# A change to a kernel

A Trainium2 kernel in raw Bass. Each change is traced through the code before it is run; then its result is given, and at the end why.

## The inputs

From the reference program:

~~~python
D_MODEL = 1024
BATCH = 1
SEQ = 256
DEPTH = 2
HEAD_DIM = 64
BRANCH_WIDTH = D_MODEL
N_BRANCH = 3
SSM_INNER = BRANCH_WIDTH
SSM_HEAD_DIM = 64
SSM_HEADS = SSM_INNER // SSM_HEAD_DIM
SSM_GROUPS = 4
SSM_HEADS_PER_GROUP = SSM_HEADS // SSM_GROUPS
SSM_STATE = 128
SSM_CONV_DIM = SSM_INNER + 2 * SSM_GROUPS * SSM_STATE
CONV_WIDTH = 4
SSD_CHUNK = 128
SWA_HEADS = BRANCH_WIDTH // HEAD_DIM
SWA_KV_HEADS = 4
SWA_GROUP = SWA_HEADS // SWA_KV_HEADS
SWA_WINDOW = 128
SWA_BLOCK = 128
FOX_HEADS = BRANCH_WIDTH // HEAD_DIM
FOX_BLOCK = 128
ROPE_THETA = 10000.0
NORM_EPS = 1e-6
IN_SIZES = (SSM_CONV_DIM, SSM_INNER, SSM_HEADS,
            SWA_HEADS * HEAD_DIM, SWA_KV_HEADS * HEAD_DIM, SWA_KV_HEADS * HEAD_DIM, BRANCH_WIDTH,
            FOX_HEADS * HEAD_DIM, FOX_HEADS * HEAD_DIM, FOX_HEADS * HEAD_DIM, FOX_HEADS, BRANCH_WIDTH,
            N_BRANCH * D_MODEL)
N_IN = sum(IN_SIZES)
DEPTH_2 = 1
MEM_LEN = 256
SSM_WIDTH = 512
SSM_GROUP = 16
SSM_STATE_2 = 64
def setup_inputs(seed=0):
    out = dict(first_inputs(seed))
    for name, value in second_inputs(seed + 1).items():
        if name != "x":
            out[name + "_2"] = value
    return out
def setup_inputs(seed=0):
    import zlib
    import numpy as np
    out = dict(_drawn_inputs(seed))
    spreads = {}
    factors = {'sinks': 3.731,
     'g_mem_2': 8.0,
     'lam_re_2': 64.0,
     'log_dt_2': 173.504,
     'c_im_2': 28.816,
     'g_q_2': 26.126,
     'g_k_2': 35.378,
     'g_qm_2': 6.594,
     'g_km_2': 7.961,
     'b_group_2': 52.976,
     'b_expert_2': 36.951,
     'lam_im_2': 8.0,
     'b_re_2': 8.0,
     'b_im_2': 8.0,
     'c_re_2': 8.0,
     'w_glu_2': 4.385,
     'g_ffn_2': 6.909}
    for name, (base, spread) in spreads.items():
        noise = np.random.default_rng([zlib.crc32(name.encode()), seed]).standard_normal(out[name].shape)
        drawn = base * np.exp(spread * noise) if base else spread * noise
        out[name] = __import__('jax').numpy.asarray(drawn.astype(out[name].dtype))
    for name, factor in factors.items():
        out[name] = (out[name] * factor).astype(out[name].dtype)
    return out
~~~

## The kernel

This version passes the check below. Parts that the changes do not touch are left out, as marked.

~~~python
from contextlib import ExitStack
from dataclasses import dataclass
import itertools
import numpy as np
import concourse.bass as bass
from concourse import mybir
F32 = mybir.dt.float32
F32R = mybir.dt.float32r
BF16 = mybir.dt.bfloat16
I32 = mybir.dt.int32
ALU = mybir.AluOpType
ACT = mybir.ActivationFunctionType
AX = mybir.AxisListType.X
ADD, SUB, MUL, MAX, MIN = ALU.add, ALU.subtract, ALU.mult, ALU.max, ALU.min
P = 128
D = 1024
S = 256
T = S // P
# ... lines 19 to 27 left out
CH = 512
# ... lines 29 to 39 left out
N_IN2 = GATES2 + 3 * D
SG, SH, SN = 32, 16, 64
ST = SG * SN // P
# ... lines 43 to 50 stand in the diff
SLOT_QUARTERS = SLOTS // 256
LAST_START = [SLOTS - (P // 2 if paired else P) for paired in PAIRED]
UNITS_OF = 12
N_UNITS = UNITS_OF * BLOCKS
RING, LOOK = 8, 6
# ... lines 56 to 82 left out
def braid(main, **sides):
    for side, pieces in BRAID:
        next(sides[side])
        for _ in range(pieces):
# ... lines 87 to 100 left out
class Own:
# ... lines 102 to 104 left out
    def did(self, inst, sem=None, value=None):
        sem = self.sem if sem is None else sem
        if value is None:
            value = self.n.get(sem.name, 0) + 1
        self.n[sem.name] = value
        inst.then_inc(sem, 1)
        self.last = (sem, value)
# ... lines 112 to 152 left out
def build(nc, d, out):
    ctx = ExitStack()
    with ctx:
# ... lines 156 to 159 left out
        def over_tile(name, cols, tile, skip=0, dt=F32R):
            return nc.alloc_sbuf_tensor_at(name, [P, cols], dt, offset=starts[tile] + 4 * skip)
# ... lines 162 to 164 left out
        in_ident, in_consts, in_cols, in_rows, in_mem, in_pos = (sem("in_" + n) for n in ("ident", "consts", "cols", "rows", "mem", "pos"))
# ... lines 166 to 173 left out
        full = [sem(f"full{i}") for i in range(8)]
# ... lines 175 to 188 left out
        in_moe = [sem(f"in_moe{i}") for i in range(6)]
# ... lines 190 to 195 left out
        consts = sb("consts", 1280)
# ... lines 197 to 201 left out
        R = [sb(f"r{i}", T * D) for i in range(11)]
        w_raw = sb("w_raw", 6 * PK * CH)
        w_halves = [(sb(f"w_hi{i}", PK * CH, F32R), sb(f"w_lo{i}", PK * CH, F32R)) for i in range(4)]
        bias_rows = [sb(f"bias{i}", CH) for i in range(2)]
# ... lines 206 to 208 left out
        scratch = [sb(f"scratch{i}", CH) for i in range(4)]
# ... lines 210 to 213 left out
        selmask = sb("selected_mask", T * S, BF16)
        bank_all = ctx.enter_context(nc.psum_tensor("bank", [P, 8 * CH], F32))
        banks = [bank_all[:, i * CH:(i + 1) * CH] for i in range(8)]
        ident, upto, ones_gt = consts[:, 0:128], consts[:, 128:256], consts[:, 256:512]
        ones, above = consts[:, 256:384], consts[:, 384:512]
# ... lines 219 to 274 left out
        def split(tag, src, pair, n_k, ready=None, heads=None, col0=None, whole=False):
            scaled_splits[0] += col0 is not None and not whole
            return Split(tag, src, pair, n_k, ready, heads, col0, scaled_splits[0], whole)
        def cols_of(tag, w, c0, n, dst3, dcol, kind="plain", scale=None, lhs=hT, whole=False):
            got = []
            for o in range(0, n, CH):
                m = min(CH, n - o)
                got.append(Chunk((tag, o // CH), lhs, w[:, c0 + o:c0 + o + m], KD, m, kind,
                                 dst=lambda t, o=o, m=m: dst3[:, t, dcol + o:dcol + o + m], scale=scale, whole=whole))
            return got
        def mix_of(tag, y3, n_k, wg, wp, bias, first, lhs=None, **ready):
            whole = n_k < KD
            yk = lhs if lhs is not None else (y_all[:, 0:n_k, :],) if whole else tuple(a[:, 0:n_k, :] for a in yT)
            hk = (h_all,) if whole else hT
            sp = None if y3 is None else split(tag, y3, yk, n_k, whole=whole, **ready)
            got = []
            for i, n0 in enumerate(range(0, D, CH)):
                got.append(Chunk((tag, "gate", i), hk, wg[:, n0:n0 + CH], KD, CH, "gate", bias=None if bias is None else bias[:, n0:n0 + CH],
                                 split=sp if i == 0 else None, whole=whole))
                got.append(Chunk((tag, "branch", i), yk, wp[:, n0:n0 + CH], n_k, CH, "branch", first=first, needs=sp,
                                 dst=lambda t, n0=n0: m3[:, t, n0:n0 + CH], whole=whole))
            return got
        def out_of(tag, w, ready, whole=False, scale=None):
# ... lines 298 to 329 left out
        for l in range(LAYERS):
# ... lines 331 to 334 left out
            thin = Chunk(("narrow", l), hT, d["w_narrow"][l], KD, NARROW, "turned", dst=scratch[0][0:NARROW, 0:S], pk=KD)
# ... lines 336 to 348 left out
            L.append(e)
# ... lines 350 to 368 left out
        def gate_place(tag):
            if tag == "dsa":
                return lambda n, t: scratch[2 * n + t][:, :]
            tile = R[{"mem": 7, "ssm": 5}[tag]]
            return lambda n, t: tile[:, (2 * n + t) * CH:(2 * n + t + 1) * CH]
        def mix2(i, tag, y3, wup, lhs=None, first=False, **ready):
            yk, place = (y_all[:, 0:4, :],) if lhs is None else lhs, gate_place(tag)
            sp = None if y3 is None else split((tag, 2), y3, yk, 4, whole=True, **ready)
# ... lines 377 to 389 left out
        pieces = []
        def add_pieces(c):
            if c.pk == KD:
                pieces.append((c.src.rearrange("p (k n) -> p k n", k=KD), c.n, KD))
                return
            for k0 in range(0, c.n_k, PK):
                pieces.append((c.src[k0 * P:(k0 + PK) * P, :].rearrange("(k p) n -> p k n", p=P), c.n, PK))
# ... lines 397 to 402 left out
        n_halved = len(pieces)
# ... lines 404 to 406 left out
        def first_unit(x):
            return 0 if x == 0 else UNITS_OF * x - 4
        def units_in(x):
            return 8 if x == 0 else UNITS_OF if x < BLOCKS else 4
        def step_of(u):
            return (0, u) if u < 8 else (1 + (u - 8) // UNITS_OF, (u - 8) % UNITS_OF)
        def whole_unit(u):
            x, i = step_of(u)
            return PAIRED[x - 1] and x > 0 and (i >= 8 or x == BLOCKS)
        halved_units = [u for u in range(N_UNITS) if not whole_unit(u)]
        halved_before = list(itertools.accumulate((not whole_unit(u) for u in range(N_UNITS)), initial=0))
# ... lines 418 to 421 left out
            return hi[:, c:c + D], lo[:, c:c + D]
        def halves_due(u):
# ... lines 424 to 433 stand in the diff
        windows = [tuple(by_k(over_tile(f"window_{n}{i}", KD * P, *window_at[n, i])[:, :], KD) for n in ("hi", "lo")) for i in range(2)]
        def stationary(x):
# ... lines 436 to 447 left out
        slots = over_tile("slots", T * SLOTS, "scratch0")[:, :].rearrange("p (t s) -> p t s", t=T)
        router = by_k(R[1][:, 0:KD * (NGRP + EXP)], KD)
# ... lines 450 to 457 stand in the diff
        position = bias_rows[1][:, 240:244]
        start_f, before, beyond = (bias_rows[1][:, 248 + 36 * i:248 + 36 * i + BLOCKS] for i in range(3))
        key_col, rank_col, count_col, offset_col = (bias_rows[1][0:EXP, 460 + i:461 + i] for i in range(4))
        expert_i = bias_rows[1][:, 464:464 + BLOCKS].bitcast(I32)
        offset_all, count_all = (scratch[2][:, 224 + 36 * i:224 + 36 * i + BLOCKS] for i in range(2))
        order_cols = scratch[2][0:EXP, 0:EXP + 3 * BLOCKS]
        ahead, ahead_count = scratch[2][0:EXP, 160:192], scratch[2][0:EXP, 192:224]
        position_i = bias_rows[1][:, 376:380].bitcast(I32)
        start_i = bias_rows[1][:, 384:384 + BLOCKS].bitcast(I32)
        row_i = bias_rows[1][:, 424:424 + BLOCKS].bitcast(I32)
        unit_row, lane, index_row = consts[:, 1088:1216], consts[:, 1267:1268], consts[:, 1218:1250]
        counting, stacked = consts[:, CH:2 * CH], consts[:, CH:CH + P // 2]
# ... lines 470 to 472 left out
        def halves(n):
            hi, lo = w_halves[n % 4]
            _, cols, k = pieces[n]
            return tuple(a[:, 0:k * cols].rearrange("p (k n) -> p k n", k=k) for a in (hi, lo))
        def raw_of(n):
            c = (n % 6) * PK * CH
            _, cols, k = pieces[n]
            return w_raw[:, c:c + k * cols].rearrange("p (k n) -> p k n", k=k)
        acc, used_at, last_pv = {}, {}, {}
# ... lines 482 to 491 left out
        def tensor_program(e):
# ... lines 493 to 506 left out
            def transposes(key, blocks, width=4, first=0):
                for g, b0 in enumerate(range(0, len(blocks), width), first):
# ... lines 509 to 511 left out
                    done.then_inc(full[b], 1)
            def blocks_of(y3, n_k):
                return [y3[:, t, k * P:(k + 1) * P] for t in range(T) for k in range(n_k)]
            def do_split(s):
                if s.ready is not None and not s.by_columns:
                    e.wait_ge(*s.ready)
                w = width_of(s)
                for g, _, k in groups_of(s):
                    t = g % T if s.by_columns else g * w // s.n_k
                    if s.heads is not None:
# ... lines 522 to 527 left out
            def await_split(s, group=None):
                if group is not None:
                    await_drained(("split", s.tag, group))
                elif s.col0 is None or s.whole:
# ... lines 532 to 549 left out
            def used(n, inst):
                inst.then_inc(w_used, 1)
                n_used[0] += 1
                used_at[n] = (w_used, n_used[0])
            def dense(chunks):
                for c in chunks:
                    if c.split is not None:
                        do_split(c.split)
                    by_columns = c.needs is not None and c.needs.by_columns
                    if c.needs is not None:
                        await_split(c.needs, 1 if by_columns else None)
                    if c.out == "turned":
# ... lines 562 to 565 left out
                        done.then_inc(full[b], 1)
                        used_at[n] = (full[b], acc[(c.name, 0)][1])
                        yield
                        continue
                    if c.whole:
                        mine = []
                        for i in range(T * c.n_k // PK):
# ... lines 573 to 575 left out
                            if t == 0:
                                mine.append(whole_piece())
# ... lines 578 to 583 left out
                            if k0 + PK == c.n_k:
                                done.then_inc(full[b], 1)
                                used_at[n] = (full[b], acc[(c.name, t)][1])
                            elif t == T - 1:
# ... lines 588 to 592 left out
                    if c.bias is not None:
                        slot = n_bias[0] % 2
                        n_bias[0] += 1
                        e.wait_ge(in_bias[slot], 16 * ((n_bias[0] + 1) // 2))
                        for t, (b, bank) in enumerate(got):
                            done = e.matmul(bank[:, 0:c.n], inverse[:, t * P:(t + 1) * P], bias_halves[slot][:, 0:c.n], start=True, stop=False)
                        done.then_inc(bias_used, 1)
                    for k0 in range(0, c.n_k, c.pk):
                        if c.halved is not None and k0 in (0, 4):
# ... lines 602 to 606 left out
                        for t, (b, bank) in enumerate(got):
                            for k in range(PK):
                                kk = k0 + k
                                done = product(bank[:, 0:c.n], tuple(a[:, kk, t * P:(t + 1) * P] for a in c.lhs), (hi[:, k, :], lo[:, k, :]),
                                               kk == 0 and c.bias is None, kk == c.n_k - 1)
                            if ends:
                                done.then_inc(full[b], 1)
                        if ends:
                            used_at[n] = (full[got[1][0]], acc[(c.name, 1)][1])
# ... lines 616 to 618 left out
            def attention(tag, units, heads, dv, keys_of, products, rest, v_of, p_buf, pT_buf):
                per_bank = min(CH // dv, heads)
                filled = {}
                for i in range(len(units) + 2):
                    if i < len(units):
# ... lines 624 to 629 left out
                        for j in range(2):
                            last[j].then_inc(full[got[j][0]], 1)
                    if 1 <= i <= len(units):
# ... lines 633 to 640 left out
                        done.then_inc(full[b], 1)
                    if i >= 2:
# ... lines 643 to 646 left out
                        for j in range(2):
# ... lines 648 to 659 left out
                            if filled[g] == per_bank:
                                done.then_inc(full[b], 1)
                    yield
            def mamba(l):
                for half in range(2):
                    await_drained((((f"xbc{half}", l), 1), 1))
                    transposes(("raw", l, half), blocks_of(xbc[half], KD))
                    if half == 0:
# ... lines 668 to 671 left out
                        done.then_inc(full[b], 1)
# ... lines 673 to 682 left out
                e.matmul(bank[:, 16:32], upto, adt[:, 1, :], start=True, stop=True).then_inc(full[b], 1)
# ... lines 684 to 686 left out
                for g in range(0, GROUPS, 2):
# ... lines 688 to 690 left out
                    done.then_inc(full[b], 1)
                yield
                for t in range(T):
# ... lines 694 to 696 left out
                    done.then_inc(full[b], 1)
                yield
                todo = [(t, g) for t in range(T) for g in range(GROUPS)]
                for n in range(len(todo) + 1):
                    if n < len(todo):
# ... lines 702 to 706 left out
                        done.then_inc(full[b], 1)
                    if n >= 1:
# ... lines 709 to 718 left out
                        done.then_inc(full[b], 1)
# ... lines 720 to 742 left out
            def forget(l):
# ... lines 744 to 751 left out
                done.then_inc(full[b], 1)
# ... lines 753 to 799 left out
            def sparse():
# ... lines 801 to 805 left out
                for t in range(T):
                    for par in range(2):
# ... lines 808 to 811 left out
                        done.then_inc(full[b], 1)
# ... lines 813 to 817 left out
                def masks(h, t, dst):
                    return e.matmul(dst, idbf[:, :], selmask[:, t * S:(t + 1) * S], start=False, stop=True)
# ... lines 820 to 832 left out
            def ssm():
# ... lines 834 to 836 left out
                def inputs(u):
                    k, j2 = divmod(u, 2)
                    e.wait_ge(in_b[k % 2], 32 * (k // 2 + 1))
                    for w in range(2):
# ... lines 841 to 843 left out
                        done.then_inc(full[b], 1)
                def outputs(k):
# ... lines 846 to 852 left out
                    done.then_inc(full[b], 1)
# ... lines 854 to 866 left out
                for k in range(0, 4, 2):
# ... lines 868 to 871 left out
                    done.then_inc(full[b], 1)
# ... lines 873 to 877 left out
            def route_quarter(q):
# ... lines 879 to 885 left out
                if q == 3:
                    done.then_inc(full[b], 1)
# ... lines 888 to 898 left out
            def moe():
                gate_up, down, turned, chosen_banks, misc = Banks([0, 1]), Banks([2, 3]), Banks([4]), Banks([5, 6]), Banks([7])
                route_quarter(2)
                turn_quarter(3)
                route_quarter(3)
# ... lines 904 to 916 stand in the diff
                def select(q, f, ring=chosen_banks):
                    i, half = divmod(f, 2)
# ... lines 919 to 923 left out
                    done.then_inc(full[b], 1)
                def turn_hidden(x):
# ... lines 926 to 938 left out
                    done.then_inc(full[b], 1)
# ... lines 940 to 946 left out
                for x in range(BLOCKS + 1):
                    for i in range(units_in(x)):
                        u = first_unit(x) + i
# ... lines 950 to 959 left out
                        if i == units_in(x) - 4 and x:
                            await_drained(("hid", x - 1))
# ... lines 962 to 968 stand in the diff
                        else:
                            e.wait_ge(m_lo, halved_before[u] + 1)
# ... lines 971 to 980 left out
                            else:
                                k = i % 4
                                for n, (b, bank) in enumerate(got):
                                    done = product(bank[:, :], tuple(a[:, k * P:(k + 1) * P] for a in hid_t[(x - 1) % 2]),
# ... lines 985 to 991 stand in the diff
            for l in range(LAYERS):
                weave(dense(L[l]["first"]), first(l), n_pieces(L[l]["first"]), FIRST, 0)
# ... lines 994 to 1012 left out
        def vector_program(v):
# ... lines 1014 to 1016 left out
            def await_full(key):
                b, n = acc[key]
                v.wait_ge(full[b], n)
# ... lines 1020 to 1025 left out
            def ts(out_, a, s1, s2, op0, op1=None, sem=None, value=None):
                o.did(v.tensor_scalar(out_, a, s1, s2, op0) if op1 is None else v.tensor_scalar(out_, a, s1, s2, op0, op1), sem, value)
            def stt(out_, a, s1, b, op0, op1, sem=None, value=None):
                o.did(v.scalar_tensor_tensor(out_, a, s1, b, op0, op1), sem, value)
            def rsqrt(r, x, scale, tmp, by=None):
                var, guess = (var_made, rs_guess) if by is None else by
                ts(x, x, scale, EPS, MUL, ADD, var)
                v.wait_ge(guess, nx(guess))
                for _ in range(1 if by is None else 2):
# ... lines 1035 to 1053 left out
            def split_half(s, half):
                for j in range(T):
# ... lines 1056 to 1059 left out
                    tt(by_k(scratch[2 + j][:, :], 4), by_k(bank[:, :], 4), bc(small_cols[:, s.col0 + 4 * half:s.col0 + 4 * half + 4], P), MUL, drained[b], n)
                for j in range(T):
                    hi, lo = (a[:, 4 * half:4 * half + 4, j * P:(j + 1) * P] for a in s.pair)
                    v.wait_ge(half_made, nx(half_made))
                    tt(lo, by_k(scratch[2 + j][:, :], 4), hi.bitcast(F32), SUB, split_made)
# ... lines 1065 to 1076 left out
            def do_split(s):
                groups = list(groups_of(s))
                w = width_of(s)
                if s.whole:
                    for g, (dst,), k in groups if s.col0 is not None else ():
# ... lines 1082 to 1084 left out
                if s.col0 is None:
# ... lines 1086 to 1090 left out
                for g in range(len(groups) + 1):
                    if g < len(groups):
# ... lines 1093 to 1096 left out
                        tt(by_k(scratch[2 + g % 2][:, 0:w * P], w), by_k(bank[:, 0:w * P], w), bc(small_cols[:, s.col0 + k:s.col0 + k + w], P), MUL, drained[b], n)
                    if g:
                        hi, lo = groups[g - 1][1]
                        v.wait_ge(half_made, nx(half_made))
                        tt(lo, by_k(scratch[2 + (g - 1) % 2][:, 0:w * P], w), hi.bitcast(F32), SUB, split_made)
            def evict(c, tiles):
                for t in tiles if c.out != "turned" else ():
                    if c.out == "silu":
                        e_t = scratch[n_silu[0] % 2]
# ... lines 1106 to 1109 left out
                    elif c.out == "branch" and c.whole:
# ... lines 1111 to 1119 left out
                    elif c.out == "branch":
                        await_drained(((c.name[0], "gate", c.name[2]), t))
                        b, n, bank = await_full((c.name, t))
                        if c.first:
                            stt(c.dst(t), scratch[2 + t][:, :], 1.0, bank[:, :], ADD, MUL, drained[b], n)
                        else:
                            stt(scratch[2 + t][:, :], scratch[2 + t][:, :], 1.0, bank[:, :], ADD, MUL, drained[b], n)
                            o.prev()
                            tt(c.dst(t), c.dst(t), scratch[2 + t][:, :], ADD, merged_ready)
                    elif c.out == "residual":
# ... lines 1130 to 1135 left out
            def feed(upto):
                while n_fed[0] <= min(upto, n_halved - 1):
# ... lines 1138 to 1173 left out
            def mamba(l):
# ... lines 1175 to 1177 left out
                offset = small_cols[:, col["conv_b"]:col["conv_b"] + 16]
# ... lines 1179 to 1459 left out
            def sparse():
# ... lines 1461 to 1497 left out
                for t in range(T):
# ... lines 1499 to 1529 left out
                    ts(selmask[:, t * S:(t + 1) * S], isc, -1.0, -NEG, ADD, MUL, sel_ready)
# ... lines 1531 to 1627 left out
            def first_of_highest(x, m, top, hot, key):
                order = consts[:, 1056:1056 + m].unsqueeze(1).to_broadcast([P, T, m])
# ... lines 1630 to 1639 left out
            def low_half(n):
                v.wait_ge(m_hi, n + 1)
                hi, lo = unit_halves(n)
                tt(lo, unit_raw(halved_units[n]), hi.bitcast(F32), SUB, m_lo)
# ... lines 1644 to 1647 left out
                tt(gained[:, t, cols], x3[:, t, cols], gain_row[:, cols], MUL, gained_made)
            def bridge():
                yield
# ... lines 1651 to 1656 stand in the diff
                gain_quarter(1)
                yield
                gain_quarter(2)
                yield
            def route():
# ... lines 1662 to 1689 left out
                over_groups(second, h2)
                tt(hot1, hot1, hot2, ADD)
                o.prev()
                over_groups(chosen, h1)
# ... lines 1694 to 1700 stand in the diff
                stt(key, total, 64.0, key, MUL, ADD)
                stt(key_col, total_col, 64.0, lane[0:EXP, :], MUL, ADD)
# ... lines 1703 to 1711 left out
                for i, col in enumerate((lane[0:EXP, :], count_col)):
                    ts(order_cols[:, EXP + i * BLOCKS:EXP + (i + 1) * BLOCKS], block_rank[0:EXP, :], rank_col, col, ALU.is_equal, MUL, order_in)
# ... lines 1714 to 1720 stand in the diff
                o.prev()
                tt(tok(place), tok(bank[:, 0:T * EXP]), offset.unsqueeze(1).to_broadcast([P, T, EXP]), ADD, drained[b], n)
                tt(count_all, by_rank[:, EXP + BLOCKS:EXP + 2 * BLOCKS], block_skip, SUB)
                tt(offset_all, by_rank[:, EXP + 2 * BLOCKS:EXP + 3 * BLOCKS], block_skip, ADD, drained[bo], no)
                o.prev()
                tt(placed, both, place.unsqueeze(1).to_broadcast([P, 2, T * EXP]), MUL)
# ... lines 1727 to 1739 left out
            def starts():
                tt(start_f, offset_all, block_last, MIN)
                o.prev()
                o.did(v.tensor_copy(start_i, start_f), starts_ready)
                tt(before, offset_all, start_f, SUB)
                o.prev()
                tt(beyond, before, count_all, ADD)
# ... lines 1747 to 1754 left out
            def low_quarter(q):
                half, t = QUARTERS[q]
                dst, src = quarter_of(q)
                v.wait_ge(ht_hi_made, q + 1)
                stt(dst[1], src, row_r[:, t:t + 1], dst[0].bitcast(F32), MUL, SUB, ht_lo_made)
# ... lines 1760 to 1778 left out
            def move_window(x):
# ... lines 1780 to 1783 left out
                start = v.value_load(start_i[0:1, x:x + 1], min_val=0, max_val=LAST_START[x])
                if x >= 2:
                    v.wait_ge(m_used, first_unit(x - 2) + 8)
                v.tensor_copy(window_parts(x)[1], xs[1][:, :, bass.DynSlice(start, SLOTS - LAST_START[x])]).then_inc(window_lo, 1)
            def moe():
# ... lines 1789 to 1815 stand in the diff
                            v.wait_ge(drained[bg], ng)
                            bu, nu = acc[("up", y)]
                            v.wait_ge(m_used, first_unit(y) + 8)
# ... lines 1819 to 1822 left out
                        if x and i == (3 if x < BLOCKS else 0):
                            b, n, bank = await_full(("hid", x - 1))
                            v.wait_ge(hid_hi_made, x)
                            hi, lo = hid_t[(x - 1) % 2]
                            if PAIRED[x - 1]:
# ... lines 1828 to 1837 stand in the diff
                            move_window(x + 1)
                        if (x, i) == (1, 5):
# ... lines 1840 to 1850 left out
            def first(l):
# ... lines 1852 to 1858 left out
                if l == 0:
                    v.wait_ge(in_ident, 16)
                    v.wait_ge(in_consts, 16)
                    o.did(v.tensor_copy(maskbf[:, 0:3 * P], consts[:, 512:896]))
                    o.did(v.tensor_copy(picks[:, :], consts[:, 1250:1267]))
# ... lines 1864 to 1897 left out
        def scalar_program(a):
# ... lines 1899 to 1902 left out
            def await_full(key):
                b, n = acc[key]
                a.wait_ge(full[b], n)
# ... lines 1906 to 1909 left out
            def feed(upto):
                while n_fed[0] <= min(upto, n_halved - 1):
# ... lines 1912 to 1914 left out
                    if n >= 4:
                        a.wait_ge(*used_at[n - 4])
# ... lines 1917 to 1932 left out
            def split_half(s, half):
                for j in range(T):
                    await_drained(("split", s.tag, 2 * half + j))
                    a.copy(s.pair[0][:, 4 * half:4 * half + 4, j * P:(j + 1) * P], by_k(scratch[2 + j][:, :], 4)).then_inc(half_made, 1)
            def do_split(s):
                w = width_of(s)
                if s.whole:
                    for g, (dst,), k in groups_of(s) if s.col0 is None else ():
                        b, bank = await_full(("split", s.tag, g))
                        if s.scale is None:
# ... lines 1943 to 1946 left out
                for g, (hi, lo), k in groups_of(s):
                    if s.col0 is None:
                        b, bank = await_full(("split", s.tag, g))
                        a.copy(hi, by_k(bank[:, 0:w * P], w)).then_inc(half_made, 1)
                    else:
                        await_drained(("split", s.tag, g))
                        a.copy(hi, by_k(scratch[2 + g % 2][:, 0:w * P], w)).then_inc(half_made, 1)
            def evict(c, tiles):
# ... lines 1955 to 1960 left out
                for t in tiles:
                    if c.out == "plain":
# ... lines 1963 to 1965 left out
                        else:
                            by = row_r if c.scale is None else row_q
                            a.mul(c.dst(t), bank[:, 0:c.n], by[:, t:t + 1]).then_inc(drained[b], 1)
                    elif c.out == "silu":
# ... lines 1970 to 1972 left out
                        a.activation(scratch[len(silus) % 2][:, 0:c.n], bank[:, 0:c.n], ACT.Tanh, scale=row_h[:, t:t + 1]).then_inc(tanh_made, 1)
                        silus.append((c.name, t))
                    elif c.out == "gate" and c.whole:
                        b, bank = await_full((c.name, t))
                        a.activation(c.dst(t), bank[:, :], ACT.Tanh, scale=0.5).then_inc(drained[b], 1)
                    elif c.out == "gate":
                        if gate_free[t] is not None:
                            a.wait_ge(*gate_free[t])
                        if t == 0 and c.split is not None and c.split.col0 is not None and not c.split.whole:
                            a.wait_ge(split_made, 4 * c.split.order)
                        b, bank = await_full((c.name, t))
                        a.activation(scratch[2 + t][:, :], bank[:, :], ACT.Tanh, scale=row_h[:, t:t + 1]).then_inc(drained[b], 1)
# ... lines 1985 to 2170 left out
            def move_window(x):
# ... lines 2172 to 2175 left out
                start = a.value_load(start_i[0:1, x:x + 1], min_val=0, max_val=LAST_START[x])
                if x >= 2:
                    a.wait_ge(m_used, first_unit(x - 2) + 8)
# ... lines 2179 to 2185 stand in the diff
                    await_full(("router",))
                a.copy(unit_halves(n)[0], unit_raw(u)).then_inc(m_hi, 1)
# ... lines 2188 to 2210 left out
            def moe():
                square_quarter(3).then_inc(squares_summed, 1)
                a.wait_ge(token_factor, 1)
# ... lines 2214 to 2221 stand in the diff
                    for i in range(units_in(x)):
                        u = first_unit(x) + i
# ... lines 2224 to 2237 left out
                        for n in halves_due(u):
                            high_half(n)
# ... lines 2240 to 2246 stand in the diff
                            move_window(x + 1)
                        if x < BLOCKS and i == 5:
                            b, n = acc[("gate", x)]
                            a.wait_ge(m_used, first_unit(x) + 4)
# ... lines 2251 to 2309 left out
        def pool_program(g):
# ... lines 2311 to 2324 left out
            def gate_biases(upto):
                every = [c for l in range(LAYERS) for c in L[l]["forget"] + L[l]["last"] if c.bias is not None]
                for c in every[n_bias[0]:upto]:
# ... lines 2328 to 2332 left out
            def scale_quarter(k):
                c0, c1 = quarter_mats(k)[2:4]
                tmc = [r[:, :].rearrange("p (i c) -> p i c", i=4) for r in bias_rows]
# ... lines 2336 to 2348 left out
            def braided():
                g.wait_ge(bias_used, sum(c.bias is not None for e in L for c in e["forget"] + e["last"]))
# ... lines 2351 to 2377 left out
            for l in range(LAYERS):
                per = len([c for c in L[l]["forget"] + L[l]["last"] if c.bias is not None])
# ... lines 2380 to 2389 left out
        def sync_program(s):
            n_piece, n_fed = [0], [0]
            def feed(upto):
                while n_fed[0] <= min(upto, len(pieces) - 1):
                    n = n_fed[0]
                    n_fed[0] += 1
                    if n >= 6 + n_halved:
                        s.wait_ge(*used_at[n - 6])
                    elif n >= 6:
                        s.wait_ge(w_lo, n - 5)
                    s.dma_start(raw_of(n), pieces[n][0]).then_inc(in_raw[n % 6], 16)
# ... lines 2401 to 2429 left out
            def ssm():
                yield
                for u in range(8):
                    if u in (1, 3):
                        for w in range(2):
                            b, n = acc[("bu", u // 2, 1, w)]
                            s.wait_ge(full[b], n)
                        load_b(u // 2 + 2)
                    if u in (3, 5):
                        b, n = acc[("ys", (u - 3) // 2)]
                        s.wait_ge(full[b], n)
# ... lines 2441 to 2451 left out
            s.dma_start(ident, d["consts"][:, 0:P]).then_inc(in_ident, 16)
# ... lines 2453 to 2456 left out
            s.dma_start(consts[:, P:1280], d["consts"][:, P:1280]).then_inc(in_consts, 16)
# ... lines 2458 to 2471 left out
            s.wait_ge(full[b], n)
# ... lines 2473 to 2475 left out
                load_b(k)
                load_c(k)
# ... lines 2478 to 2495 stand in the diff
                wr = R[1][:, 0:KD * n_r].rearrange("p (k n) -> p k n", k=KD)
                s.dma_start(wr[:, :, 0:NGRP], d["w_group"].rearrange("(k p) n -> p k n", p=P)).then_inc(in_router, 16)
# ... lines 2498 to 2500 left out
                s.dma_start(counting, d["consts"][:, 1280:1280 + CH]).then_inc(in_counting, 16)
                s.dma_start(bias_rows[0][:, 0:3 * BLOCKS], d["consts"][:, 1280 + CH:1280 + CH + 3 * BLOCKS]).then_inc(in_blocks, 16)
                b, n = acc[("split", ("mem", 2), 1)]
                s.wait_ge(full[b], n)
# ... lines 2505 to 2517 stand in the diff
            s.wait_ge(stored, 16 * T)
def shape_constants():
# ... lines 2520 to 2543 left out
    c[:, 1280 + CH:] = BLOCK_RANK + BLOCK_SKIP + LAST_START
    return c
def kernel(**inputs):
# ... lines 2547 to 2552 left out
    def add(v):
        c0 = sum(x.shape[1] for x in cols)
        cols.append(v.reshape(-1, P).T)
        return c0
    for l in range(LAYERS):
# ... lines 2558 to 2560 left out
        at.append(e)
    e = {n: add(a[n + "_2"][0]) for n in ("g_mem", "g_mix", "g_ffn", "lam_re", "lam_im", "d_skip")}
    e["log_dt"] = add(np.repeat(a["log_dt_2"][0], SN))
    at.append(e)
    rows, rat = [], []
    def addr(v):
        r0 = sum(len(x) for x in rows)
        rows.append(v.reshape(-1))
        return r0
    for l in range(LAYERS):
        rat.append(addr(a["dt_bias"][l]))
# ... lines 2572 to 2576 left out
    rat.append(e)
# ... lines 2578 to 2587 left out
    arrays = {"x": a["x"][0], "w_in": a["w_in"], "w_proj": a["w_proj"], "w_out": a["w_out"],
              "consts": shape_constants(), "cols": np.concatenate(cols, 1), "rows": np.concatenate(rows)[None, :],
# ... lines 2590 to 2596 left out
    for n in ("w_mem_kv", "w_glu", "w_up_ssm", "w_up_dsa", "w_up_mem", "w_group", "w_expert", "w_gate", "w_up", "w_down"):
        arrays[n] = a[n + "_2"][0]
    feed, d = {}, {}
    for n, v in arrays.items():
        v = np.ascontiguousarray(v)
        feed["in_" + n] = v
        d[n] = nc.dram_tensor("in_" + n, v.shape, mybir.dt.from_np(v.dtype), kind="ExternalInput").ap()
    d["cols_at"], d["rows_at"] = at, rat
    d["gate_rows"] = nc.dram_tensor("gate_rows", (3, LAYERS * 3 * D), F32R, kind="Internal").ap()
    d["y_rows"] = nc.dram_tensor("y_rows", (2 * S, D), F32, kind="Internal").ap()
    out = nc.dram_tensor("out_x", (S, D), F32, kind="ExternalOutput").ap()
# ... lines 2608 to 2610 left out
~~~

## The check

Each version is built for the chip and then run in the instruction-level simulator with its race detector on. The run must end, and the outputs must be finite and agree with the reference within bounds. A version can fail by a data race, a semaphore race, a deadlock, NaN or inf, wrong values, a read of memory that it has not written, or a refusal by the build. The simulator fills memory that was never written with NaN and refuses most reads of bytes that still belong to an earlier tile.

## Change 1, to the kernel above

~~~diff
--- before.py
+++ after.py
@@ -43,8 +43,8 @@
 TOPK = min(256, S // 4)
 EXP, FF = 32, 512
 NGRP, EPG = 4, 8
-BLOCK_RANK = [0, 0, 1, 1, 2, 2] + list(range(3, EXP))
-BLOCK_SKIP = [0, P, 0, P, 0, P] + [0] * (EXP - 3)
+BLOCK_RANK = [0, 0, 1, 1, 2, 3, 4, 5, 6, 2] + list(range(7, EXP))
+BLOCK_SKIP = [0, P, 0, P, 0, 0, 0, 0, 0, P] + [0] * (EXP - 7)
 BLOCKS = len(BLOCK_RANK)
 PAIRED = [min(S, 2 * S // (r + 1)) - skip <= P // 2 for r, skip in zip(BLOCK_RANK, BLOCK_SKIP)]
 SLOTS = 2 * S
@@ -424,10 +424,13 @@
             return range(*(min(halved_before[u + i] + LOOK, len(halved_units)) for i in range(2)))
         def slot_of(i):
             return R[8 + i][:, :] if i < 3 else w_raw[:, (i - 3) * 2 * D:(i - 2) * 2 * D]
+        def load_of(u):
+            x, i = step_of(u)
+            return (i // 2, x) if x < BLOCKS and i < 8 else (4 + i % 4 // 2, x - 1)
         def unit_raw(u):
-            return slot_of((u // 2) % 6)[:, (u % 2) * D:(u % 2 + 1) * D]
+            return slot_of(load_of(u)[0])[:, (u % 2) * D:(u % 2 + 1) * D]
         def fill_steps(x):
-            return (3, 4, 5, 6, 7) if x == 0 else (1, 3, 5) if x == 1 else ()
+            return (6, 7) if x == 0 else (0, 1, 2, 3, 4, 5) if x == 1 else ()
         ht = [tok(over_tile(f"ht_{n}", T * D, f"r{2 + i}")[:, :]) for i, n in enumerate(("hi", "lo"))]
         xs = tuple(by_k(over_tile(f"xs_{n}", KD * SLOTS, f"r{4 + 2 * j}")[:, :], KD) for j, n in enumerate(("hi", "lo")))
         window_at = {("hi", 0): ("r2", 0), ("lo", 0): ("r2", D), ("hi", 1): ("scratch2", 0), ("lo", 1): ("r0", D)}
@@ -450,8 +453,10 @@
         gain_row = R[1][:, D:2 * D]
         block_rank, block_skip, block_last = (bias_rows[0][:, i * BLOCKS:(i + 1) * BLOCKS] for i in range(3))
         count, offset = bias_rows[0][:, 108:140], bias_rows[0][:, 140:172]
-        chosen, second = (bias_rows[0][:, 240 + 64 * i:304 + 64 * i] for i in range(2))
-        both = bias_rows[0][:, 240:368].rearrange("p (c e) -> p c e", c=2)
+        chosen_bf = nc.alloc_sbuf_tensor_at("chosen", [P, 2 * T * EXP], BF16, offset=starts["bias0"] + 4 * 240)
+        chosen, second = (chosen_bf[:, i * T * EXP:(i + 1) * T * EXP] for i in range(2))
+        upto_bf, ones_bf = selmask[:, 0:P], selmask[:, P:2 * P]
+        both = chosen_bf[:, :].rearrange("p (c e) -> p c e", c=2)
         place = bias_rows[0][:, 368:432]
         key = bias_rows[0][:, 432:464]
         placed = bias_rows[1][:, 112:240].rearrange("p (c e) -> p c e", c=2)
@@ -904,13 +909,13 @@
                 e.wait_ge(mask_ready, 1)
                 b, bank = take(misc, ("count",))
                 m0, m1 = chosen[:, 0:EXP], chosen[:, EXP:2 * EXP]
-                e.matmul(bank[:, 0:EXP], upto, m0, start=True, stop=True)
-                e.matmul(bank[:, EXP:2 * EXP], ones, m0, start=True, stop=False)
-                e.matmul(bank[:, EXP:2 * EXP], upto, m1, start=False, stop=True)
-                e.matmul(bank[:, 2 * EXP:3 * EXP], ones, m0, start=True, stop=False)
-                e.matmul(bank[:, 2 * EXP:3 * EXP], ones, m1, start=False, stop=True)
-                e.matmul(bank[0:EXP, 3 * EXP:3 * EXP + 1], m0, ones[:, 0:1], start=True, stop=False)
-                e.matmul(bank[0:EXP, 3 * EXP:3 * EXP + 1], m1, ones[:, 0:1], start=False, stop=True).then_inc(full[b], 1)
+                e.matmul(bank[:, 0:EXP], upto_bf, m0, start=True, stop=True)
+                e.matmul(bank[:, EXP:2 * EXP], ones_bf, m0, start=True, stop=False)
+                e.matmul(bank[:, EXP:2 * EXP], upto_bf, m1, start=False, stop=True)
+                e.matmul(bank[:, 2 * EXP:3 * EXP], ones_bf, m0, start=True, stop=False)
+                e.matmul(bank[:, 2 * EXP:3 * EXP], ones_bf, m1, start=False, stop=True)
+                e.matmul(bank[0:EXP, 3 * EXP:3 * EXP + 1], m0, ones_bf[:, 0:1], start=True, stop=False)
+                e.matmul(bank[0:EXP, 3 * EXP:3 * EXP + 1], m1, ones_bf[:, 0:1], start=False, stop=True).then_inc(full[b], 1)
                 e.wait_ge(order_in, 4)
                 b, bank = take(turned, ("order",))
                 e.matmul(bank[:, 0:EXP + 3 * BLOCKS], ones[0:EXP, :], order_cols, start=True, stop=True).then_inc(full[b], 1)
@@ -962,7 +967,7 @@
                             got = [take(down, ("down", x - 1, n)) for n in range(2)]
                         if whole_unit(u):
                             k, raw = i % 4, unit_raw(u)
-                            e.wait_ge(in_moe[(u // 2) % 6], 16 * (u // 12 + 1))
+                            e.wait_ge(in_moe[load_of(u)[0]], 16 * (load_of(u)[1] + 1))
                             for n, (b, bank) in enumerate(got):
                                 done = e.matmul(bank[0:P // 2, :], hid_whole[(x - 1) % 2][:, k * P // 2:(k + 1) * P // 2],
                                                 raw[:, n * CH:(n + 1) * CH], start=k == 0, stop=k == 3)
@@ -985,7 +990,7 @@
                                                    (hi[:, n * CH:(n + 1) * CH], lo[:, n * CH:(n + 1) * CH]), k == 0, k == 3)
                         done.then_inc(m_used, 1)
                         if i in fill_steps(x):
-                            f = 5 * x + fill_steps(x).index(i)
+                            f = 2 * x + fill_steps(x).index(i)
                             if f == 0:
                                 e.wait_ge(slots_ready, 2)
                             select(1, f)
@@ -1651,6 +1656,7 @@
                 v.wait_ge(in_router, 32)
                 g_ffn = small_cols[:, COLS2["g_ffn"]:COLS2["g_ffn"] + KD]
                 tt(router, router, bc(g_ffn, NGRP + EXP), MUL, router_ready)
+                o.did(v.tensor_copy(selmask[:, 0:2 * P], consts[:, P:3 * P]))
                 yield
                 v.wait_ge(in_gain, 16)
                 gain_quarter(0)
@@ -1694,7 +1700,6 @@
                 o.prev()
                 o.did(v.tensor_copy(key, index_row), mask_ready)
                 low_quarter(0)
-                low_quarter(1)
                 v.wait_ge(in_blocks, 16)
                 b, n, bank = await_full(("count",))
                 total, total_col = bank[:, T * EXP:(T + 1) * EXP], bank[0:EXP, 3 * EXP:3 * EXP + 1]
@@ -1714,7 +1719,7 @@
                 o.prev()
                 ts(order_cols[:, 0:EXP], ident[0:EXP, 0:EXP], offset_col, None, MUL, sem=order_in)
                 ts(order_cols[:, EXP + 2 * BLOCKS:EXP + 3 * BLOCKS], block_rank[0:EXP, :], rank_col, offset_col, ALU.is_equal, MUL, order_in)
-                low_quarter(2)
+                low_quarter(1)
                 bo, no, by_rank = await_full(("order",))
                 o.did(v.tensor_copy(expert_i, by_rank[:, EXP:EXP + BLOCKS]), order_ready)
                 o.did(v.tensor_copy(offset, by_rank[:, 0:EXP]))
@@ -1789,27 +1794,25 @@
                 route()
                 v.wait_ge(in_counting, 16)
                 slots_of(0)
+                low_quarter(2)
                 low_quarter(3)
                 fill(0, 1)
                 fill(0, 3)
                 low_half(0)
                 fill(0, 5)
+                low_half(1)
                 fill(0, 7)
-                low_half(1)
+                for n in range(2, LOOK):
+                    low_half(n)
                 slots_of(1)
                 tt(stacked, ident[:, 0:P // 2], ident[:, P // 2:P], ADD, stacked_made)
-                low_half(2)
                 starts()
-                for n in range(3, LOOK):
-                    low_half(n)
                 weighing = weights()
                 next(weighing)
                 late = []
                 for x in range(BLOCKS + 1):
                     for i in range(units_in(x)):
                         u = first_unit(x) + i
-                        for n in halves_due(u):
-                            low_half(n)
                         y = x if i == 8 else 0 if (x, i) == (1, 0) else None
                         if y is not None and y < BLOCKS:
                             bg, ng = acc[("gate", y)]
@@ -1828,10 +1831,12 @@
                                 tt(hid_whole[(x - 1) % 2], gate_t[(x - 1) % 2], bank[:, FF // 2:FF], MUL, drained[b], n)
                             else:
                                 tt(lo[:, :], bank[:, :], hi[:, :].bitcast(F32), SUB, drained[b], n)
+                        for n in halves_due(u):
+                            low_half(n)
                         if late and late[0][0] <= u:
                             fill(*late.pop(0)[1])
                         if i in fill_steps(x):
-                            f = 5 * x + fill_steps(x).index(i)
+                            f = 2 * x + fill_steps(x).index(i)
                             if f % 2:
                                 late.append((u + 1, (1, f)))
                         if i == (8 if x else 4) and x + 1 < BLOCKS:
@@ -2179,7 +2184,7 @@
                 a.copy(window_parts(x)[0], xs[0][:, :, bass.DynSlice(start, SLOTS - LAST_START[x])]).then_inc(window_hi, 1)
             def high_half(n):
                 u = halved_units[n]
-                a.wait_ge(in_moe[(u // 2) % 6], 16 * (u // 12 + 1))
+                a.wait_ge(in_moe[load_of(u)[0]], 16 * (load_of(u)[1] + 1))
                 if n >= RING:
                     a.wait_ge(m_used, halved_units[n - RING] + 1)
                 elif n == 0:
@@ -2214,8 +2219,10 @@
                 for q in range(len(QUARTERS)):
                     high_quarter(q)
                 for f in range(0, 8, 2):
+                    if f == 6:
+                        high_half(0)
                     fill(0, f)
-                for n in range(LOOK):
+                for n in range(1, LOOK):
                     high_half(n)
                 late = []
                 for x in range(BLOCKS + 1):
@@ -2240,7 +2247,7 @@
                         if late and late[0][0] <= u:
                             fill(*late.pop(0)[1])
                         if i in fill_steps(x):
-                            f = 5 * x + fill_steps(x).index(i)
+                            f = 2 * x + fill_steps(x).index(i)
                             if f % 2 == 0:
                                 late.append((u + 1, (1, f)))
                         if i == (8 if x else 4) and x + 1 < BLOCKS:
@@ -2478,18 +2485,16 @@
             run(dense(e2["u"]))
             braid(dense(e2["side"]), S=ssm(), C=idle(14), M=idle(8))
             run(dense(e2["memory"]))
-            n_load = [0]
-            def load_half(expert, kind, j):
-                n = n_load[0]
-                n_load[0] += 1
-                if n >= 6:
-                    u = 2 * (n - 6)
+            def load_half(expert, x, kind, j):
+                slot = 2 * ("w_gate", "w_up", "w_down").index(kind) + j
+                if x:
+                    u = first_unit(x - 1) + 2 * slot if slot < 4 else first_unit(x) + 8 + 2 * j
                     s.wait_ge(*((m_used, u + 2) if whole_unit(u) else (m_lo, halved_before[u + 2])))
-                elif n >= 3:
+                elif slot >= 3:
                     for r in range(2):
-                        s.wait_ge(*used_at[max(m for m in range(len(pieces)) if m % 6 == 2 * (n - 3) + r)])
+                        s.wait_ge(*used_at[max(m for m in range(len(pieces)) if m % 6 == 2 * (slot - 3) + r)])
                 source = d[kind][bass.DynSlice(expert, 1)].rearrange("e (p k) n -> p (e k n)", p=P)
-                s.dma_start(slot_of(n % 6), source[:, j * 2 * D:(j + 1) * 2 * D]).then_inc(in_moe[n % 6], 16)
+                s.dma_start(slot_of(slot), source[:, j * 2 * D:(j + 1) * 2 * D]).then_inc(in_moe[slot], 16)
             def bridge():
                 s.wait_ge(states_ready, 4)
                 n_r = NGRP + EXP
@@ -2505,13 +2510,21 @@
                 yield from idle(len(BRIDGE))
             weave(dense(e2["last"]), bridge(), n_pieces(e2["last"]), BRIDGE)
             s.wait_ge(order_ready, 1)
-            before_it = None
-            for x in range(BLOCKS + 1):
-                expert = s.value_load(expert_i[0:1, x:x + 1], min_val=0, max_val=EXP - 1) if x < BLOCKS else None
-                for y, kind in ((expert, "w_gate"), (expert, "w_up"), (before_it, "w_down")):
-                    for j in range(2 if y is not None else 0):
-                        load_half(y, kind, j)
-                before_it = expert
+            experts = []
+            def load_down(x, j, whole):
+                if 0 <= x < BLOCKS and whole == whole_unit(first_unit(x + 1) + (8 if x + 1 < BLOCKS else 0) + 2 * j):
+                    load_half(experts[x], x, "w_down", j)
+            for x in range(BLOCKS + 2):
+                if x < BLOCKS:
+                    experts.append(s.value_load(expert_i[0:1, x:x + 1], min_val=0, max_val=EXP - 1))
+                    load_half(experts[x], x, "w_gate", 0)
+                    load_half(experts[x], x, "w_gate", 1)
+                for j in range(2):
+                    load_down(x - 2, j, True)
+                    if x < BLOCKS:
+                        load_half(experts[x], x, "w_up", j)
+                for j in range(2):
+                    load_down(x - 1, j, False)
             for t in range(T):
                 s.wait_ge(x_final, t + 1)
                 s.dma_start(out[t * P:(t + 1) * P, :], x3[:, t, :]).then_inc(stored, 16)
~~~

### Trace

1. Hunks in order.
 - Block tables: `BLOCK_RANK`/`BLOCK_SKIP` move the second block of rank 2 from index 5 to index 9.
 - `load_of` maps a unit to (slot, block), and `fill_steps` becomes (6,7) and (0..5).
 - `chosen`/`second` become BF16 inside bias0, and `upto_bf`/`ones_bf` live in `selmask`.
 - The count matmuls take BF16 operands.
 - The PE wait on `in_moe` and the PE fill index change.
 - `bridge` gains a copy into `selmask`.
 - `low_quarter(1)` and `low_quarter(2)` move later.
 - The vector `moe` prelude is reordered, and `halves_due` moves after the gate/hid work.
 - The scalar `high_half` wait changes, and `high_half(0)` moves before `fill(0, 6)`.
 - Sync: fixed slots, `load_half`, `load_down`, list `experts`.

2. Tables. The rank list has 10+25 = 35 entries and the skips 10+25 = 35, so BLOCKS stays 35. `PAIRED`: ranks 0..2 without a skip give 256, 256, 170; with skip 128 ranks 0 and 1 give 128; ranks 3..6 give 128, 102, 85, 73. Index 9 gives 170-128 = 42, so it is paired, and rank 7 gives 64, also paired. Paired is therefore exactly x >= 9. The window length `SLOTS - LAST_START[x]` follows `PAIRED`, so block 9 gets 64 for at most 42 rows. Do overlapping rows depend on block order? `before` and `beyond` bound each block's rows by its own offset and count; the lines that apply them are left out.

3. Units. `first_unit(x)` = 12x-4. Step 0 is units 0..7. Step 1 is units 8..19, of which 16..19 are down of block 0. `load_of(0)` = (0,0), `load_of(7)` = (3,0), `load_of(8)` = (0,1), `load_of(16)` = (4,0), `load_of(19)` = (5,0). The last step has x = 35 and units 416..419: (4,34), (4,34), (5,34), (5,34). `first_unit` is always even, so `u % 2` still picks the half within a slot.

4. Is every load issued once and in block order per slot? Gate and up load in loop x. Down of blocks 0..8 is not whole and loads at the end of loop x+1. Down of block 9 tests unit first_unit(10)+8 with `PAIRED[9]`, so it is whole and loads in loop 11. Block 34 tests unit 416, whole, and loads in loop 36. `range(BLOCKS + 2)` reaches 36. So block b is the (b+1)-th load of its slot, which matches `16 * (load_of(u)[1] + 1)`.

5. Is a slot overwritten early? Slot 0 of block 1 waits u = 0: `m_lo` >= `halved_before[2]` = 2. That means low halves 0 and 1 are done; `low_half` waits `m_hi`, so the scalar reads are done too. Slot 4 of block 1 waits u = 16, the down of block 0, by `m_lo`. Slot 4 of block 9 waits unit first_unit(9)+8, whose block 8 is unpaired, so `m_lo`. Slot 4 of block 10 waits unit 124, which is whole, so `m_used` >= 126: PE has finished both units. Slots 3..5 for block 0 wait the dense pieces that used `w_raw`. No two loads of one slot are in flight together, so the DMA skill's warning about a shared semaphore does not bite.

6. Can the sync queue block itself? Loops 1 and 2 wait `m_lo` 2, 4, 6, 8, then block 2 gate/up wait 10, 12, 14, 16, and down(1) waits 18 and 20. This is also the order in which units are halved. Halves run 6 ahead: at u = 2 the vector needs half 8, whose load waited only for `m_lo` 2. At the paired end, loop 12 issues gates of 12 (halves of block 11 gates), then the first half of down(10) on `m_used` >= 126, the first half of up(12), the second half of down(10) on `m_used` >= 128, and the second half of up(12). Up(12) is first needed at the loop for first_unit(11)+6 = 134, when PE is past 126. The order holds.

7. Prelude. Scalar does fills 0, 2, 4, `high_half(0)`, fill 6, then halves 1..5. Vector does fills 1, 3, low 0, fill 5, low 1, fill 7, lows 2..5. Low 0 needs scalar past fill 4, which needs select 4. Low 1 needs fill 6, which needs select 6. There is no cycle. `high_half(0)` still awaits the router matmul, so earlier PE reads are finished.

8. Fills of the second part. f = 0,1 at steps (0,6),(0,7) and f = 2..7 at (1,0)..(1,5): `2 * x + index` covers 0..7 once. Even f goes to scalar, odd to vector. Select f=4 at u=10 needs f=2, popped by scalar at u=9. Select f=5 at u=11 needs f=3, popped by vector at u=10. Select f=7 at u=13 needs f=5, which vector pops at u=12, after its `("hid", 0)` wait at u=11. That closes only if PE turns hidden 0 before the select at i=5; that line is left out, while the vector read at i=3 points to about there. f=7 pops at u=14. `move_window(2)` comes at (1,8), u=16, after all fills on each engine. Block 1 covers slots 128..255, in the first part.

9. `halves_due` moved below the waits. At i=8 vector waits `m_used` >= first_unit(y)+8, and low halves up to first_unit+13 are already issued by then. At i=3 they reach first_unit+8. At (1,0) the wait is `m_used` 8. PE is not starved before those points.

10. BF16 masks. `chosen_bf` has 128 elements, 256 bytes, over fp32 columns 240..303, below `place` at 368. The values are 0/1 selections, exact in BF16, and the counts accumulate in fp32 PSUM. Both operands of each count matmul are BF16 now. `placed` multiplies BF16 by fp32 on VectorE, which the skill says computes in fp32. The body of `over_groups` is left out.

11. `selmask` reuse. Who writes `upto_bf`? `v.tensor_copy(selmask[:, 0:2 * P], consts[:, P:3 * P])`, upto then ones, matching the names. Does PE still read the old mask? Its mask matmuls belong to `sparse`, before the memory and last chunks; vector evicts branch chunks through `await_full`, and by the PSUM skill page matmuls complete in program order. Is the copy visible at the count? It bumps the cumulative `o` semaphore, later `o.prev()` waits include it, and PE waits `mask_ready`.

12. `low_quarter` keeps the order 0,1,2,3, all before `fill(0, 1)`. The count and order matmuls wait on `mask_ready` and `order_in`, not on low quarters, as printed. The sources sit in lines left out. `stacked` overwrites `counting` only after `slots_of(1)` on the same engine.

13. `experts` keeps 35 loaded values referenced, though the code uses at most two blocks back. The number of loads is unchanged; the Trainium skill does not say how such values hold registers.

14. No fault follows from the printed lines. The riskiest new access is the whole-down load into slots 4 and 5 from block 9 on, closed by `s.wait_ge(*((m_used, u + 2) if whole_unit(u) else ...))`. What remains is the unseen hidden-turn position and the register question. The forecast is a pass.

Verdict before the run: it passes the check (chance of passing: 79 in 100).

### Result

The version failed with a data race.

~~~text
RaceCondition: Single-core race (core 0)
WRITE(window_hi1_70) without proper synchronization with prior op READ(scratch2) which is DVE instruction #1514, but this WRITE is only synchronized with DVE instructions through #1512.
Prior Instruction I-12462 : DVE TensorTensor wait:S[dve]>=802 out=[dt.float32@bias1_set+320:[[512, 128], [1, 35]]] in=[dt.float32@bias1_set+284:[[512, 128], [1, 35]], dt.float32@scratch2_set+260:[[512, 128], [1, 35]]] op=AluOpType.add  update:S[dve]++1
Current Instruction I-16079 : ACT TensorCopy out=[dt.float32r@window_hi1_70_set:[[1024, 128], [1, 1024]]] in=[dt.float32r@xs_hi_66_set:R[Activation_tmp_16082][[4096, 128], [512, 8], [1, 128]]]  update:S[window_hi_made]++1
~~~

## Trying a fix

The Activation write is `window_hi1`, laid at `scratch2`. The unfinished read is DVE #1514, `tt(beyond, before, count_all, ADD)`: bias1 320 is `beyond`, 284 is `before`, scratch2 260 is `count_all`. Activation is ordered only through #1512, the `start_i` copy that raises `starts_ready`, two instructions earlier. Formerly `low_half(3)` followed `starts()`, so work needing `m_lo` 4 also implied `beyond`. The new loop `for n in range(2, LOOK):` runs every prelude low half before `starts()`, so `move_window(1)` at (0,4) has no such cover. A repair that leaves `offset_all` and `count_all` in scratch2 must order both scratch2 reads before the window write. Raising `starts_ready` after them does so directly, keeps the new prelude order, and depends on no low-half count.

~~~diff
--- before.py
+++ after.py
@@ -1746,8 +1746,9 @@
                 tt(start_f, offset_all, block_last, MIN)
                 o.prev()
+                tt(before, offset_all, start_f, SUB)
+                o.prev()
+                tt(beyond, before, count_all, ADD)
+                o.prev()
                 o.did(v.tensor_copy(start_i, start_f), starts_ready)
-                tt(before, offset_all, start_f, SUB)
-                o.prev()
-                tt(beyond, before, count_all, ADD)
                 o.prev()
                 ts(before, before, lane, SKIP, ALU.is_gt, MUL)
~~~

The copy now follows both reads of `offset_all` and `count_all`, and the wait before it covers `beyond`, so `starts_ready` orders the window write after them. The semaphore still rises once, and no cycle arises because `starts()` waits only on the Vector engine's own work. The remaining risk is a left-out reader of scratch2 or scratch3 after `starts()`, or a later fault in the moved fills or loads that this race hid. Chance of passing: 77 in 100.

The patched version passed the check.

The run confirms that raising `starts_ready` after `beyond` removes the reported race and exposes no further fault; the patched version was not run on a chip. The patch cures the fault. That the window write waits on `starts_ready`, and that #1512 is the copy, rests on left-out lines and on counting back. It gives up having `start_i` ready before `before` and `beyond` are computed. Keeping `low_half(3)` after `starts()` would also restore the order in the printed lines, although the fill that waited behind unit 3 is gone from there: by (0,4) Activation's `high_half(10)` waits for `in_moe[1]` 32, and the load behind it is issued only after `m_lo` 4.

## Why change 1 failed

A semaphore covers only what its engine had finished, or had learned of through its own waits, when the increment fired, so, where nothing else orders the write, the increment that the writer waits for must follow the last read of the bytes it will overwrite. The checker's message applies this rule. The architecture page of the Trainium skill calls unsynchronised access to the same memory a real hazard, so a chip could compute `beyond` from window data. Before the change, the order likely came from the fill at u = 4, which waited behind unit 3.

The trace in hindsight. Step 8 looked in the wrong place: it checked "`move_window(2)` comes at (1,8), u=16, after all fills" and asked of block 1 only which slots it reads, not what `move_window(1)` overwrites at (0,4), before any fill of the second part. Step 7 traced the moved `low_half` calls only for a cycle, and concluded "There is no cycle". It did not ask which orders those later increments had supplied.

Step 2 named `before` and `beyond` but not where their inputs lie. Three printed places together showed the overlap and the early increment: `window_at`, the `scratch[2]` definition of `offset_all` and `count_all`, and `starts()`.

Step 14 was therefore wrong to say "No fault follows from the printed lines" and to forecast a pass. It ranked the loads into slots 4 and 5 as the riskiest access. The access that failed was old code whose protection the diff removed, by moving `low_half(3)` ahead of `starts()`. The counts in steps 3 to 6 hold. The two open points, the hidden turn and the held registers, play no part in the message, and the patched version passed with both as they were.

To carry over. When a change moves work that increments a semaphore from after a read to before it, or delays another engine's wait, list the later writes that overlap that read's bytes and find what still orders each one. A semaphore raised midway through a sequence does not cover the reads that follow it.
